# A change to a kernel

A Trainium2 kernel in raw Bass. Each change is traced through the code before it is run; then its result is given, and at the end why.

## The inputs

From the reference program:

~~~python
D_MODEL = 2048
BATCH = 1
SEQ = 256
DEPTH = 1
CHUNK = 64
D_MIX = D_MODEL
NORM_EPS = 1e-6
DSA_WIDTH = D_MIX // 2
DSA_HEAD_DIM = 128
DSA_HEADS = DSA_WIDTH // DSA_HEAD_DIM
IDX_HEADS = 16
IDX_DIM = 64
TOPK_MAX = 256
ROPE_THETA = 10000.0
RWKV_WIDTH = D_MIX - DSA_WIDTH
RWKV_HEAD_DIM = 64
RWKV_HEADS = RWKV_WIDTH // RWKV_HEAD_DIM
DECAY_LORA = 64
AICL_LORA = 64
GATE_LORA = 160
GN_EPS = 64e-5
N_GROUPS = 4
EXPERTS_PER_GROUP = 4
N_EXPERTS = N_GROUPS * EXPERTS_PER_GROUP
TOP_K_IN_GROUP = 2
D_EXPERT = 512
DSA_SPLITS = (DSA_WIDTH, DSA_WIDTH, DSA_WIDTH, IDX_HEADS * IDX_DIM, IDX_DIM, IDX_HEADS)
RWKV_SPLITS = (RWKV_WIDTH, DECAY_LORA, RWKV_WIDTH, RWKV_WIDTH, AICL_LORA, GATE_LORA)
DSA_COLS = sum(DSA_SPLITS)
RWKV_COLS = sum(RWKV_SPLITS)
IN_COLS = DSA_COLS + RWKV_COLS
A_HEADS = 8
A_EXPAND = 128
A_HEAD_V = 128
A_WIDTH = A_HEADS * A_EXPAND
A_CHUNK = 16
B_GROUPS = ((128, 1), (512, 4), (2048, 16))
B_HEADS_PER_GROUP = 4
B_HEAD_DIM = 64
C_WIDTH = 768
def setup_inputs(seed=0):
    out = dict(first_inputs(seed))
    for name, value in second_inputs(seed + 1).items():
        if name != "x":
            out[name + "_2"] = value
    return out
def setup_inputs(seed=0):
    import zlib
    import numpy as np
    out = dict(_drawn_inputs(seed))
    spreads = {}
    factors = {'q_gain': 7.277,
     'k_gain': 8.0,
     'k_k': 22.336,
     'k_a': 3.0,
     'ln_x_w': 6.824,
     'ln_x_b': 26.91,
     'b_route_group': 8.0,
     'b_route_expert': 29.315,
     'rel_bias_2': 49.662,
     'mix_norm_pre_2': 5.194,
     'mix_norm_post_2': 86.251,
     'b_gate_2': 37.926,
     'hgrn_norm_w_2': 53.989,
     'conv_b_2': 64.0,
     'conv_ln_g_2': 200.0,
     'conv_ln_b_2': 200.0,
     'mlp_norm_pre_2': 21.656,
     'mlp_norm_post_2': 88.651,
     'g_ffn': 4.797}
    for name, (base, spread) in spreads.items():
        noise = np.random.default_rng([zlib.crc32(name.encode()), seed]).standard_normal(out[name].shape)
        drawn = base * np.exp(spread * noise) if base else spread * noise
        out[name] = __import__('jax').numpy.asarray(drawn.astype(out[name].dtype))
    for name, factor in factors.items():
        out[name] = (out[name] * factor).astype(out[name].dtype)
    return out
~~~

## The kernel

This version passes the check below. Parts that the changes do not touch are left out, as marked.

~~~python
from contextlib import ExitStack
import numpy as np
import concourse.bass as bass
from concourse import mybir
F32 = mybir.dt.float32
F32R = mybir.dt.float32r
U32 = mybir.dt.uint32
ALU = mybir.AluOpType
ACT = mybir.ActivationFunctionType
AX = mybir.AxisListType
P = 128
D = 2048
S = 256
T = S // P
KT = D // P
RING = 8
FEW = 4
KC = 4
NB = 512
# ... lines 20 to 30 left out
NG, EPG = 4, 4
NE = NG * EPG
FE = 512
SLICES = 16
GH, GK = 8, 128
GW = GH * GK
# ... lines 37 to 75 left out
def rotary(width):
# ... lines 77 to 79 left out
    both = np.stack([np.cos(ang.astype(np.float64)), np.sin(ang.astype(np.float64))])
# ... lines 81 to 104 left out
def over(ap, axis, n):
    a = ap.unsqueeze(axis)
    shape = list(a.shape)
    shape[axis] = n
    return a.broadcast_to(shape)
class Steps:
    def __init__(self, engine, sem):
        self.engine, self.sem, self.n = engine, sem, 0
# ... lines 113 to 117 left out
class Ring:
    def __init__(self, nc, sem, buf):
        self.buf = buf
        self.full = [sem(f"slot{i}_full") for i in range(RING)]
        self.free = [sem(f"slot{i}_free") for i in range(RING)]
        self.loads, self.uses = [0] * RING, [0] * RING
# ... lines 124 to 130 left out
    def first(self, sp, src, slots=RING, begin=0, view=None):
# ... lines 132 to 135 left out
    def rest(self, sp, src, iters, body, slots=RING):
        per, base = body // slots, [n - 1 for n in self.loads]
# ... lines 138 to 142 left out
        for j in range(slots, body):
            ap = src(iters - 1, j)
            self.load(sp, j % slots, ap, base[j % slots] + (iters - 1) * per + j // slots + 1, ap.shape[-1])
        for n in range(slots):
            self.loads[n] = base[n] + iters * per
    def done(self, engine, j, i, body, slots=RING):
        engine.wait_ge(self.free[j % slots], i * (body // slots) + (self.uses[j % slots] + j // slots + 2))
    def used(self, iters, body, slots=RING):
        for n in range(slots):
# ... lines 152 to 163 stand in the diff
        tt = slice(t * P, (t + 1) * P)
        return self.a[0][:, k, tt], self.a[1][:, k, tt]
    def begin_scalar(self, sc, cols=lambda j: NB):
        for q in range(4):
            ks = slice(q * KC, (q + 1) * KC)
            self.nc.scalar.copy(self.a[0][:, ks], self.act[:, ks]).then_inc(self.act_hi, 1)
            if q < 2:
                self.hi(sc, q, 0, cols(q))
# ... lines 172 to 189 left out
    def chunks(self, make, engine, i, first, last, cols=lambda j: NB):
# ... lines 191 to 200 left out
    def hi_half(self, sc, j, half, i, cols=NB):
        ring, slot = self.ring, j % self.slots
        if half == 0:
            sc.wait_ge(ring.full[slot], i * (16 * (self.body // self.slots)) + 16 * (ring.uses[slot] + j // self.slots + 1))
# ... lines 205 to 208 left out
        self.nc.scalar.copy(self.w[0][:, self._half(j, half), :, 0:cols],
                            self.view[:, slot, ks, 0:cols]).then_inc(self.hi_done, 1)
    def hi(self, sc, j, i, cols=NB):
        for half in range(2):
            self.hi_half(sc, j, half, i, cols)
# ... lines 214 to 218 left out
    def lo(self, ve, j, i, cols=NB):
        for half in range(2):
            self.lo_half(ve, j, half, i, cols)
    def use_half(self, pe, j, half, out, parts, k0, first, last, cols=NB, tiles=T, i=0):
# ... lines 223 to 232 left out
        mm.then_inc(self.half_used if half == 0 else self.ring.free[j % self.slots], 1)
    def use(self, pe, j, i, out, parts, k0, first, last, cols=NB, tiles=T):
        if not self.ready:
            pe.wait_ge(self.act_lo, k0 // KC + 1)
        for half in range(2):
            self.use_half(pe, j, half, out, parts, k0, first and half == 0, last and half == 1, cols, tiles, i)
# ... lines 239 to 255 left out
class Chip:
    def __init__(self, nc, ctx, dram):
        self.nc, self.dram = nc, dram
        self.psum = ctx.enter_context(nc.psum_tensor("psum", [P, 8, 512], F32))
        self.const = ctx.enter_context(nc.sbuf_tensor("const", [P, MAIN], F32))
        self.ring = Ring(nc, lambda n: ctx.enter_context(nc.semaphore(n)),
                         ctx.enter_context(nc.sbuf_tensor("ring", [P, RING, KC, NB], F32)))
        self.cols = ctx.enter_context(nc.sbuf_tensor("cols", [P, P], F32))
        self.warm = ctx.enter_context(nc.sbuf_tensor("warm", [P, 1], F32))
    def c(self, name):
        at, n = COL[name]
# ... lines 267 to 269 left out
class Stage:
    def __init__(self, chip, name):
        self.chip, self.name, self.ctx, self.sems = chip, name, ExitStack(), []
    def __enter__(self):
        return self
    def __exit__(self, *error):
        if error[0] is None:
            for sem in self.sems:
# ... lines 278 to 285 stand in the diff
    def steps(self, engine, name):
        return Steps(engine, self.sem(name))
CC = {}
_n = 0
for _k, _r in (("g_mix", KT), ("g_ffn", KT), ("mix_norm_pre_2", KT), ("mlp_norm_pre_2", KT), ("c_2", KT),
# ... lines 291 to 295 left out
    nc, ring, d = chip.nc, chip.ring, chip.dram
# ... lines 297 to 333 left out
class Normed:
    def __init__(self, chip, st, x, y, sums, out, gain, shift=None):
        self.chip, self.x, self.y, self.sums, self.out, self.gain, self.shift = chip, x, y, sums, out, gain, shift
        self.mean, self.rs, self.tmp = (st.sb(f"n_{n}", [P, T]) for n in ("mean", "rs", "tmp"))
        self.dve, self.asked, self.rooted, self.scaled, self.turned, self.left, self.left2 = (
            st.sem(f"n_{n}") for n in ("dve", "asked", "rooted", "scaled", "turned", "left", "left2"))
        self.groups = KT // 2
# ... lines 341 to 350 left out
        at = slice(q * NB, (q + 1) * NB)
# ... lines 352 to 395 left out
class Modulation:
    def __init__(self, chip, ctx):
        nc = chip.nc
        self.chip, self.used, self.loaded, self.left, self.start = chip, 0, 0, 0, 0
        self.row = ctx.enter_context(nc.sbuf_tensor("ada_row", [P, NB], F32))
        self.copied, self.stored = (ctx.enter_context(nc.semaphore(f"ada_{n}")) for n in ("copied", "stored"))
        at = CC["c_2"][0]
        self.c = lambda k: chip.cols[:, at + k:at + k + 1].broadcast_to([P, 32])
        self.bank = lambda part: chip.psum[:, 7]
    def source(self, i, j):
        part, k = divmod(self.loaded + j, KT)
        w = self.chip.dram["w_ada_2"][0]
        return w[k * P:(k + 1) * P, part * D:(part + 1) * D].rearrange("p (b n) -> p b n", n=NB)
    SPARE = 48
    def spares(self, st, tiles, conditioned):
        self.tiles, self.conditioned = tiles, conditioned
# ... lines 412 to 414 left out
    def spare_sync(self, sp):
        for j in range(self.SPARE):
# ... lines 417 to 419 left out
            sp.dma_start(self.tiles[j % 2], self.source(0, j)).then_inc(self.filled[j % 2], 16)
# ... lines 421 to 434 left out
    def spare_scalar(self, sc):
        for part in range(self.SPARE // KT):
            yield self.spare_tick(part * KT + KT - 1) + 1
            sc.wait_ge(self.spent, part * KT + KT)
# ... lines 439 to 442 left out
        ring = self.chip.ring
# ... lines 444 to 446 left out
        ring, n = self.chip.ring, (upto - self.start) // RING
        ring.loads, ring.uses = [x + n - 1 for x in self.loads], [x + n for x in self.uses]
# ... lines 449 to 452 left out
    def use(self, pe, n):
        ring, nc = self.chip.ring, self.chip.nc
        for j in range(self.used, self.used + n):
            part, k = divmod(j, KT)
            if k == 0 and part:
                pe.wait_ge(self.copied, part)
            pe.wait_ge(ring.full[j % RING], 16 * (self.uses[j % RING] + (j - self.start) // RING + 1))
            self.product(pe, j, ring.buf[:, j % RING]).then_inc(ring.free[j % RING], 1)
        self.used += n
# ... lines 462 to 467 left out
    def leave(self, sc):
        last = self.left * KT + KT - 1
        sc.wait_ge(self.chip.ring.free[last % RING], self.uses[last % RING] + (last - self.start) // RING + 2)
# ... lines 471 to 482 left out
def rwkv(chip, mixT, x1, vt, bonus, ada):
    nc, d, bank = chip.nc, chip.dram, chip.psum
# ... lines 485 to 494 left out
    with Stage(chip, "rw") as st:
# ... lines 496 to 512 left out
        low = pool_[:, 10240:10240 + 4 * S].rearrange("p (j s) -> p j s", j=4)
# ... lines 514 to 540 left out
        at = lambda r0, a, n: d["proj1"][r0:r0 + S, DSA_COLS + a:DSA_COLS + a + n].rearrange("(t p) n -> p t n", p=P)
        mu_of = lambda a, n: row(d["rwkv_shift_mix"][:, a:a + n])
        with nc.Block() as block:
# ... lines 544 to 583 left out
            def _(ve):
# ... lines 585 to 638 left out
                wide = lambda n, m: over(over(mask(n), 1, m), 1, 2)
# ... lines 640 to 937 left out
ORDER_OUT = [(0, 0), (0, 1), (1, 0), (1, 1), (0, 2), (0, 3), (1, 2), (1, 3)] + [(b, c) for b in (2, 3) for c in range(KC)]
def mix_output(chip, mixT, x1, vt, bonus, ada, weights, next_weights):
    nc, d, ring, bank = chip.nc, chip.dram, chip.ring, chip.psum
    body, turns_at, spare = len(ORDER_OUT), 3, 8
# ... lines 942 to 946 left out
    last = lambda b: max(j for j, at in enumerate(ORDER_OUT) if at[0] == b)
    spare_slot = lambda n: FEW + n % FEW
    ada.end(72)
    with Stage(chip, "wout") as st:
        split = Split(st, ring, mixT, body, slots=FEW)
        lnr = st.sb("lnr", [P, 2, AW])
        norm, stat, newton = (st.sb(n, [P, T, RH]) for n in ("norm", "stat", "newton"))
        x_in, left, rows_in, dve, centred, squared, asked, rooted, ready, turned, moved = (
            st.sem(n) for n in ("x_in", "left", "rows_in", "dve", "centred", "squared", "asked", "rooted", "ready",
                                "turned", "moved"))
        with nc.Block() as block:
# ... lines 958 to 977 left out
            def _(pe):
                def turn_rows():
                    pe.wait_ge(ready, 1)
# ... lines 981 to 1003 left out
            def _(sc):
                hi = lambda first, end: split.chunks(split.hi, sc, 0, first, end)
# ... lines 1006 to 1025 left out
            def _(ve):
# ... lines 1027 to 1056 left out
                nc.vector.tensor_tensor(sq, y, gate, ALU.mult).then_inc(ready, 1)
# ... lines 1058 to 1060 left out
                for j in range(5, body + 2):
                    if j < body:
                        lo(j, j + 1)
                    if j - 2 in [last(b) for b in range(D // NB)]:
                        if j - 2 == last(0):
                            ve.wait_ge(x_in, 16)
                        leave(ORDER_OUT[j - 2][0])
        ring.used(1, body, FEW)
        for s in range(FEW, RING):
            ring.uses[s] += spare // FEW
# ... lines 1071 to 1076 stand in the diff
    def __init__(self, chip, st):
        self.d = chip.dram
        self.w, self.b = st.sb("w", [P, KT, NG + NE]), st.sb("b", [P, NG + NE])
        self.masks = st.sb("masks", [P, NCONST - RT0])
        self.w_in, self.b_in, self.masks_in = (st.sem(n) for n in ("w_in", "b_in", "masks_in"))
# ... lines 1082 to 1088 left out
def normed_parts(chip, name, x, y, parts, gain, ada, inputs):
    nc, bank = chip.nc, chip.psum
    with Stage(chip, name) as st:
# ... lines 1092 to 1096 left out
        with nc.Block() as block:
# ... lines 1098 to 1126 left out
            def _(pe):
                ada.use(pe, 8)
                pe.wait_ge(scaled, T)
                for g in range(groups):
# ... lines 1131 to 1133 left out
                        k, t = 2 * g + q // T, q % T
                        mm = nc.tensor.transpose(bank[:, g % 4, q * P:(q + 1) * P], y[:, t, k * P:(k + 1) * P],
                                                 chip.c("ident"))
# ... lines 1137 to 1160 stand in the diff
    N = NG + NE
    with Stage(chip, "route") as st:
        w, b, masks, w_in, b_in, masks_in = inputs.w, inputs.b, inputs.masks, inputs.w_in, inputs.b_in, inputs.masks_in
        w_parts = [st.sb(f"w_{n}", [P, KT, N], F32R) for n in ("hi", "lo")]
# ... lines 1165 to 1168 left out
        sel, ep, emax = st.sb("sel", [P, T, EPG]), st.sb("ep", [P, T, EPG]), st.sb("emax", [P, T])
        big, kept, share = st.sb("big", [P, T, 8]), st.sb("kept", [P, T, 8]), st.sb("share", [P, T])
        tmp = st.sb("tmp", [P, T, NG, EPG])
        size, rank, of = st.sb("size", [P, NG]), st.sb("rank", [P, NG]), st.sb("of", [P, NG, NG])
        place, mine, where = st.sb("place", [P, T]), st.sb("mine", [P, T]), st.sb("where", [P, T, NG])
        ahead, orders = st.sb("ahead", [P, T, NG]), st.sb("orders", [P, NG])
        slots = st.sb("slots", [P, T, SLOTS], F32R)
        exact = slots[:].bitcast(F32)
        y_hi, y_lo = (st.sb(f"y_{n}", [P, T, D], F32R) for n in ("hi", "lo"))
# ... lines 1178 to 1188 left out
        with nc.Block() as block:
# ... lines 1190 to 1261 left out
            def _(ve):
# ... lines 1263 to 1338 left out
                for k in range(KT):
                    ve.wait_ge(hi_made, k + 1)
                    for src in (slice(AT[BOTH], SLOTS), slice(0, AT[BOTH])):
                        at = slice(LOW[BOTH], LOW[1]) if src.start else slice(LOW[1], T * SLOTS)
                        ins = nc.vector.scalar_tensor_tensor(rt.slot_parts[:, k, at], gather(k)[:, src], gain[:, k:k + 1],
                                                             rt.slot_parts[:, k, src].bitcast(F32), ALU.mult,
# ... lines 1345 to 1347 left out
                for r in range(1, NG):
                    n, at = CAP[r], (r - 1) * S
                    step(nc.vector.tensor_copy(back[0:n, r - 1], bank[0:n, 3 + at // 512, at % 512:at % 512 + S]))
# ... lines 1351 to 1358 stand in the diff
    last = len(ROUNDS) - 1
    body = len(ROUNDS) * one
    base = lambda s: n_up + s * one
    rank = lambda s: ROUNDS[s][0]
    tiles = lambda s: T if rank(s) == 0 else 1
    rows = lambda s: P if rank(s) == 0 else CAP[rank(s)]
    both = lambda s: rank(s) == BOTH
    wide = lambda s: T * rows(s) if both(s) else rows(s)
    half = CAP[BOTH]
# ... lines 1368 to 1375 stand in the diff
            st.sem(n) for n in ("mod_in", "mod_dve", "mod_turned", "mod_made", "squared"))
        act_done, he_done, turned, heT_hi, heT_lo, added, placed, returned = (
            st.sem(n) for n in ("act_done", "he_done", "turned", "heT_hi", "heT_lo", "added", "placed", "returned"))
        below, gated, upped = (st.sem(n) for n in ("below", "gated", "upped"))
        def parts(s):
            if rank(s) == 0:
                return split.parts
            at, low_at = (slice(x[rank(s)], x[rank(s)] + wide(s)) for x in (AT, LOW))
            if both(s):
                return lambda k, t: (rt.slot_parts[:, k, at], None)
            return lambda k, t: (rt.slot_parts[:, k, at], rt.slot_parts[:, k, low_at])
        def he_parts(s):
            if both(s):
                return lambda k, t: (heT[0][:, k, 0:wide(s)], None)
            return lambda k, t: tuple(x[:, k, t * P:t * P + rows(s)] for x in heT)
        flat = lambda k: bank[:, 4 + k].rearrange("p (k s) -> p k s", k=2)
        one_tile = bank[:, 4].rearrange("p (k s) -> p k s", k=KC)
        with nc.Block() as block:
            @block.sync
            def _(sp):
                chunk = expert_chunk(sp, rt, source)
                sp.wait_ge(ada.stored, 16 * 6)
                sp.dma_start(mod_rows, d["mod"][0:1].rearrange("a (r p) -> (a r) p", p=P)).then_inc(mod_in, 16)
                sp.dma_start(mod_bias, d["b_ada_2"].rearrange("a (r p) -> (a r) p", p=P)).then_inc(mod_in, 16)
                ring.rest(sp, chunk, 1, body)
# ... lines 1401 to 1425 stand in the diff
                    for k in range(KC):
                        for t in range(tiles(s)):
                            at = (k % 2 * T + t if rank(s) == 0 else k) * P
                            mm = nc.tensor.transpose(bank[:, 4 + (k // 2 if rank(s) == 0 else 0), at:at + n],
                                                     he[0:n, t, k * P:(k + 1) * P], chip.c("ident")[0:n, 0:n])
                    mm.then_inc(turned, 1)
                def give_back(s, b, low_bank):
                    r, n = rank(s), wide(s)
                    if b == 0:
                        pe.wait_ge(added, 4 * s + 4)
                        pe.wait_ge(heT_lo, s + 2)
                    if b > 1:
                        pe.wait_ge(returned, 4 * (r - 1) + b - 1)
                    for t in range(T):
                        mm = nc.tensor.matmul(bank[:, low_bank + b % 2 * 2 + t], back[0:n, r - 1, t * P:(t + 1) * P],
# ... lines 1441 to 1461 stand in the diff
                def f(s, j):
                    n = rows(s)
                    ring.done(sc, j, 0, body)
                    if both(s):
                        nc.scalar.copy(he[0:half, 1], bank[half:2 * half, 0]).then_inc(below, 1)
                        return
                    nc.scalar.activation(he[0:n, 0:tiles(s)], bank[0:n, 0:tiles(s)], ACT.Silu).then_inc(act_done, 1)
                def gated_silu(s):
                    sc.wait_ge(gated, ROUNDS[s][1] + 1)
                    nc.scalar.activation(he[0:half, 0], he[0:half, 0], ACT.Silu).then_inc(act_done, 1)
                def below_up(s, j):
                    ring.done(sc, j, 0, body)
                    nc.scalar.copy(he[0:half, 1], bank[half:2 * half, 2]).then_inc(below, 1)
                def turned_hi(s):
                    sc.wait_ge(turned, s + 1)
                    if rank(s) == 0:
                        for k in range(2):
                            ins = nc.scalar.copy(heT[0][:, 2 * k:2 * k + 2], flat(k))
                    else:
                        ins = nc.scalar.copy(heT[0][:, :, 0:rows(s)], one_tile[:, :, 0:rows(s)])
                    ins.then_inc(heT_hi, 1)
                hi(0, 0, 6)
                f(0, 3)
# ... lines 1485 to 1500 stand in the diff
                for b in range(4):
                    sc.wait_ge(returned, 4 * (rank(last - 1) - 1) + b + 1)
# ... lines 1503 to 1508 left out
            def _(ve):
# ... lines 1510 to 1530 left out
                def turned_lo(s):
# ... lines 1532 to 1541 left out
                    ins.then_inc(heT_lo, 1)
                def add(s, b, j):
                    n, cols = wide(s), slice(b * NB, (b + 1) * NB)
                    ring.done(ve, j, 0, body)
                    if rank(s) == 0:
                        if 0 < s < last and ends(s - 1):
                            ve.wait_ge(returned, 4 * (rank(s - 1) - 1) + b + 1)
                        ins = nc.vector.tensor_tensor(x1[:, :, cols], x1[:, :, cols], bank[:, low(s, b):low(s, b) + 2],
                                                      ALU.add)
                    elif ROUNDS[s][1] == 0:
                        ins = nc.vector.tensor_copy(sums[0:n, cols], bank[0:n, low(s, b)])
                    else:
                        ve.wait_ge(added, 4 * s)
                        ins = nc.vector.tensor_tensor(sums[0:n, cols], sums[0:n, cols], bank[0:n, low(s, b)], ALU.add)
                    ins.then_inc(added, 1)
                def give_back(s, b, low_bank):
                    cols, at = slice(b * NB, (b + 1) * NB), low_bank + b % 2 * 2
                    ve.wait_ge(placed, 4 * (rank(s) - 1) + b + 1)
                    if low_bank == 0:
                        ve.wait_ge(added, 4 * last + b + 1)
                    nc.vector.tensor_tensor(x1[:, :, cols], x1[:, :, cols], bank[:, at:at + 2], ALU.add).then_inc(returned, 1)
# ... lines 1563 to 1566 left out
                lo(0, n_up, n_up + 2)
# ... lines 1568 to 1570 left out
                ve.sem_inc(mod_made, 1)
                for part, name in ((1, "mix_norm_pre_2"), (4, "mlp_norm_pre_2")):
                    g, c0 = modc[:, part * KT:(part + 1) * KT], CC[name][0]
# ... lines 1574 to 1589 stand in the diff
                        lo(base(last), 2 + b, 3 + b)
                    add(last, b, base(last) + b)
                    give_back(last - 1, b, 0)
        ring.used(1, body)
def feed_forward(chip, act, out, weights, per, x, squares0, gain, shift, part, post):
    nc, ring, bank, d = chip.nc, chip.ring, chip.psum, chip.dram
# ... lines 1596 to 1598 left out
    n_up = 4
    one = n_up + KC
    body, last = one * per, SLICES - 1
    rounds, left = divmod(last, per)
    pair = lambda b: 4 if b % 2 == 0 else 6
    base = lambda e: n_up + e * one
    at = lambda i, e, step, first: i * (per * step) + (e * step + first)
    with Stage(chip, "mlp") as st:
        split = Split(st, ring, act, body)
        n_sums = st.sb("n_sums", [P, T, 2])
        norm = Normed(chip, st, x, out, n_sums[:], act, gain, shift)
        r_ss, r_rs, r_nt = (st.sb(n, [P, T]) for n in ("r_ss", "r_rs", "r_nt"))
        r_dve, r_asked, r_rooted, r_summed, n_summed, cleared = (
# ... lines 1612 to 1618 stand in the diff
        ss, rs, nt = (st.sb(n, [P, T]) for n in ("ss", "rs", "nt"))
        rows_in, dve, squared, asked, rooted, summed, stored = (
            st.sem(n) for n in ("rows_in", "dve", "squared", "asked", "rooted", "summed", "stored"))
        he_parts = lambda k, t: tuple(x[:, k, t * P:(t + 1) * P] for x in heT)
# ... lines 1623 to 1629 left out
        with nc.Block() as block:
            @block.sync
            def _(sp):
                ring.first(sp, weights, RING, FEW)
                sp.wait_ge(split.act_lo, KT // KC)
# ... lines 1635 to 1645 left out
            def _(pe):
                def up(i, j0):
                    for j in range(n_up):
                        split.use(pe, j0 + j, i, lambda t, j=j: bank[:, 2 * (j // KC) + t], split.parts,
                                  j % KC * KC, j % KC == 0, j % KC == KC - 1)
                def down(i, e, j0):
                    pe.wait_ge(heT_lo, at(i, e, 1, 1))
                    for b in range(4):
                        if b > 0:
                            pe.wait_ge(added, at(i, e, 4, b))
                        split.use(pe, j0 + b, i, lambda t, b=b: bank[:, pair(b) + t], he_parts, 0, True, True)
                def turn_he(i, e):
                    pe.wait_ge(he_done, at(i, e, 1, 3))
                    for k in range(KC):
                        for t in range(T):
                            q = k % 2 * T + t
                            mm = nc.tensor.transpose(bank[:, 4 + k // 2, q * P:(q + 1) * P],
                                                     he[:, t, k * P:(k + 1) * P], chip.c("ident"))
                    mm.then_inc(turned, 1)
                def step(i, e):
                    up(i, base(e))
                    down(i, e, base(e) + n_up)
                    pe.wait_ge(added, at(i, e, 4, 4))
# ... lines 1669 to 1676 left out
            def _(sc):
                hi = lambda i, j0, first, end: split.chunks(split.hi, sc, i, j0 + first, j0 + end)
                def f(i, e, j):
                    ring.done(sc, j, i, body)
                    sc.wait_ge(he_done, at(i, e, 1, 2))
                    nc.scalar.activation(act_[:], bank[:, 0:2], ACT.Relu).then_inc(act_done, 1)
# ... lines 1683 to 1708 left out
                for b in range(D // NB):
                    if b == D // NB - 1:
                        nc.scalar.activation(warm[:], chip.c("ones")[:, 0:1], ACT.Sqrt)
                    sc.wait_ge(added, final + b + 1)
# ... lines 1713 to 1719 left out
            def _(ve):
                lo = lambda i, j0, first, end: split.chunks(split.lo, ve, i, j0 + first, j0 + end)
                def f(i, e):
                    ve.wait_ge(act_done, at(i, e, 1, 2))
                    nc.vector.tensor_tensor(he[:], act_[:], act_[:], ALU.mult).then_inc(he_done, 1)
                def turned_lo(i, e):
# ... lines 1726 to 1730 left out
                    ins.then_inc(heT_lo, 1)
                def add(i, e, b, j):
                    ring.done(ve, j, i, body)
                    ve.wait_ge(added, at(i, e, 4, b + 1))
                    cols = slice(b * NB, (b + 1) * NB)
                    nc.vector.tensor_tensor(out[:, :, cols], out[:, :, cols], bank[:, pair(b):pair(b) + 2],
                                            ALU.add).then_inc(added, 1)
# ... lines 1738 to 1764 left out
                ve.sem_inc(added, 1)
# ... lines 1766 to 1781 left out
                ve.wait_ge(added, final + 4)
# ... lines 1783 to 1798 left out
class Ticks:
    def __init__(self, *parts):
        self.now, self.parts = 0, [[part, next(part)] for part in parts]
# ... lines 1802 to 1807 left out
        while any(due is not None for _, due in self.parts):
            self()
class Rooms:
    def __init__(self, chip, st):
        self.slots = chip.ring.buf[:, FEW:].rearrange("p s k n -> p (s k n)")
        self.work = None
        self.tab, self.most, self.total = st.sb("tab", [BUCKETS + 1, BH]), st.sb("most", [P, 2, 1]), st.sb("total", [P, 2, 1])
# ... lines 1815 to 1820 left out
class BiasRows:
    def __init__(self, chip, st, rooms):
        self.chip = chip
        self.vec = tiled(rooms.flat(0, BH * BVEC), BVEC)
        self.tabw = tiled(rooms.flat(BH * BVEC, BH * P), P)[0:BUCKETS + 1]
        self.hot = tiled(rooms.flat(BH * BVEC + BH * P, len(GROUPS) * BVEC), BVEC)[0:BUCKETS + 1]
        self.tab = rooms.tab
        self.tab_in, self.dve, self.wide, self.made, self.vecs, self.stored = (
            st.sem(n) for n in ("tab_in", "tab_dve", "wide", "bias_made", "vecs", "rows_out"))
# ... lines 1830 to 1838 left out
    def tensor(self, pe):
        yield 4
        pe.wait_ge(self.wide, 1)
# ... lines 1842 to 1847 left out
    def vector(self, ve):
# ... lines 1849 to 1854 left out
        ve.sem_inc(self.wide, 1)
# ... lines 1856 to 1859 left out
class Convolution:
    C0, PAD = 4 * GW + 3 * BW, CK - 1
    TAPS = 11
    def __init__(self, chip, st, rooms, yT, start, stored):
        self.chip, self.start, self.stored = chip, start, stored
# ... lines 1865 to 1885 left out
        for x, at in ((self.a, self.C0), (self.g, self.C0 + CW)):
            sp.dma_start(x, d["proj2"][:, at:at + CW].rearrange("(t p) n -> p t n", p=P)).then_inc(self.ag_in, 16)
    def tensor(self, pe, bias):
        chip, nc, bank = self.chip, self.chip.nc, self.chip.psum
# ... lines 1890 to 1909 left out
        nc, bank = self.chip.nc, self.chip.psum
# ... lines 1911 to 1925 left out
        nc, bank, acc, step = self.chip.nc, self.chip.psum, self.acc, Steps(ve, self.dve)
# ... lines 1927 to 1967 left out
class Recurrence:
    LEVELS, FIRST, EACH = 8, 24, 4
    TURNS = (3, 3, 4, 5, 6, 7, 7, 8)
    def __init__(self, chip, st, rooms, yT, start, stored):
        self.chip, self.yT, self.start, self.stored = chip, yT, start, stored
        heads = lambda a: tiled(a, S)
        wide = lambda a: tiled(a, GW)
# ... lines 1975 to 1980 left out
        self.at, self.at01 = tiled(rooms.flat(2 * W, GH * T * P), P), tiled(rooms.slot(0, 0, GH * P), P)
# ... lines 1982 to 1995 left out
        self.after = start + self.FIRST + self.EACH * self.LEVELS
# ... lines 1997 to 2019 left out
        nc, bank = self.chip.nc, self.chip.psum
        for g, (src, _) in enumerate(self.turns):
# ... lines 2022 to 2062 left out
        nc, bank, step = self.chip.nc, self.chip.psum, Steps(sc, self.act)
# ... lines 2064 to 2071 left out
        for g, (_, dst) in enumerate(self.turns):
# ... lines 2073 to 2112 left out
    def vector(self, ve):
        nc, bank, step = self.chip.nc, self.chip.psum, Steps(ve, self.dve)
        at_, n = CC["hgrn_lb_logits_2"]
        logits = self.chip.cols[:, at_:at_ + n]
        e, lb, la, l1, kT, pre, suf, qh, kh, at = (self.e, self.lb, self.la, self.l1, self.kT, self.pre, self.suf, self.qh,
                                                   self.kh, self.at)
# ... lines 2119 to 2153 left out
        ve.sem_inc(self.ready, 1)
# ... lines 2155 to 2162 left out
        for lvl in range(self.LEVELS):
# ... lines 2164 to 2172 left out
            if lvl < self.LEVELS - 1:
# ... lines 2174 to 2176 left out
                lo, hi = self.halves(suf, lvl)[0], self.halves(pre, lvl)[1]
# ... lines 2178 to 2180 left out
                ve.sem_inc(self.ready, 1)
# ... lines 2182 to 2206 left out
class DilatedAttention:
    EACH = 5
    def __init__(self, chip, st, rooms, yT, start, stored):
        self.chip, self.yT, self.start, self.stored = chip, yT, start, stored
# ... lines 2211 to 2242 left out
        chip, nc, bank, n3 = self.chip, self.chip.nc, self.chip.psum, len(GROUPS)
# ... lines 2244 to 2246 left out
        for g, (src, _) in enumerate(self.turns):
# ... lines 2248 to 2292 left out
        nc, bank, n3 = self.chip.nc, self.chip.psum, len(GROUPS)
        for g, (_, dst) in enumerate(self.turns):
# ... lines 2295 to 2318 left out
        nc, bank, n3, step = self.chip.nc, self.chip.psum, len(GROUPS), Steps(ve, self.dve)
# ... lines 2320 to 2340 left out
SPANS = ((0, GH), (GH, GH + 2), (GH + 2, KT))
def gate_rows(d, g):
    return d["proj1"][1:1 + S, g * NB:(g + 1) * NB].rearrange("(t p) n -> p t n", p=P)
class Merge:
    def __init__(self, chip, st, rooms, yT, part, post):
        self.chip, self.yT, self.post = chip, yT, post
        self.at = slice(part * D, (part + 1) * D)
        self.merged = yT[:].rearrange("p (t k) s -> p t (k s)", t=T)
# ... lines 2349 to 2355 stand in the diff
         self.squared, self.left) = (
            st.sem(f"mg_{n}") for n in ("used", "taken", "dve", "turned", "m_hi", "m_lo", "row_in", "rows_in", "row_made",
                                        "squared", "left"))
    def wide(self, bank):
        return tiled(bank, S)
# ... lines 2361 to 2363 left out
def second_mixers(chip, x1, yT, gain, shift, sums, squares, weights, next_weights):
    nc, ring, d, bank = chip.nc, chip.ring, chip.dram, chip.psum
    n_in = len(BLOCKS)
    body = (WO0 + ROUNDS2) * KC
# ... lines 2368 to 2371 left out
    with Stage(chip, "mx") as st:
        split = Split(st, ring, yT, body, slots=FEW)
# ... lines 2374 to 2378 left out
        rooms.work = early.enter_context(nc.sbuf_tensor("mx_work", [P, n_work], F32))
# ... lines 2380 to 2391 left out
        with nc.Block() as block:
# ... lines 2393 to 2430 left out
            def _(pe):
                tick = Ticks(rows_.tensor(pe), conv.tensor(pe, rows_), hg.tensor(pe, conv), da.tensor(pe, hg))
                def stream(j, n, c, half):
                    gate, width = n >= n_in, cols(j)
# ... lines 2435 to 2446 left out
                def product(j, i, q, half):
                    k = RANGES[q] * KC + half * split.HALF
                    b = next(b for b, (lo, hi) in enumerate(SPANS) if lo <= k < hi)
                    first, last = k == (0, GH, 12)[b], k == (GH - 2, GH, 10)[b]
# ... lines 2451 to 2495 left out
            def _(sc):
# ... lines 2497 to 2523 left out
                for j in range(body):
                    n, c = divmod(j, KC)
                    g = n - n_in + 1
                    for half in range(2):
# ... lines 2528 to 2546 left out
                        if ABC0 < n <= WO0 and c == 1 and half == 1:
# ... lines 2548 to 2550 left out
                            for h in range(2):
                                sc.wait_ge(mg.turned, 2 * i + h + 1)
                                nc.scalar.copy(mg.parts[0][:, 4 * i + 2 * h:4 * i + 2 * h + 2],
                                               mg.wide(bank[:, 6 + h])).then_inc(mg.m_hi, 1)
# ... lines 2555 to 2627 left out
class SparseAttention:
    A, B, C, E = 46, 68, 104, 156
    def __init__(self, chip, st, pool, lent, qkT, mixT, in_dram):
        self.chip, self.mixT, self.in_dram = chip, mixT, in_dram
# ... lines 2632 to 2636 left out
        at = 3 * T * AW
# ... lines 2638 to 2647 left out
        self.ss, self.rs, self.rt = (st.sb(n, [P, 2, T, NH]) for n in ("ss", "rs", "rt"))
# ... lines 2649 to 2694 left out
        src, _ = self.turn_of(g)
# ... lines 2696 to 2700 left out
        nc, bank = self.chip.nc, self.chip.psum
# ... lines 2702 to 2770 left out
    def scalar(self, sc):
        nc, bank = self.chip.nc, self.chip.psum
        keys = lambda t: (t + 1) * P
        wide = lambda b: bank[:, b].rearrange("p (k s) -> p k s", k=2)
# ... lines 2775 to 2857 left out
        nc, bank, step = self.chip.nc, self.chip.psum, Steps(ve, self.dve)
# ... lines 2859 to 2954 left out
def first_stream(chip, pool, sums, qkT, actT, gain, weights, dst, first_row, ada):
    nc, ring, d, bank = chip.nc, chip.ring, chip.dram, chip.psum
    blocks = len(BLOCKS1)
    body = blocks * KC
    rows = dst[first_row:first_row + S].rearrange("(t p) (b n) -> b p t n", p=P, n=W1)
    pair = lambda n: slice(n % 2 * T, n % 2 * T + T)
    tiles = lambda a: a.rearrange("p (t n) -> p t n", t=T)
    flat = ring.buf[:].rearrange("p s k n -> p (s k n)")
    with Stage(chip, "in1") as st:
        split = Split(st, ring, actT, body, slots=FEW, width=W1, view=ring.packed(W1, FEW))
# ... lines 2965 to 3055 left out
    up = d["w_e_up"][0].rearrange("e (c k p) n -> e c p k n", p=P, k=KC)
    down = d["w_e_down"][0].rearrange("e (k p) (b n) -> e b p k n", p=P, n=NB)
    def staggered(i, j, n_up, per):
        one = n_up + KC
# ... lines 3060 to 3079 left out
        is_up, f, q = staggered(i, j, 4, 2)
# ... lines 3081 to 3091 left out
        chip = Chip(nc, ctx, d)
# ... lines 3093 to 3158 left out
~~~

## The check

Each version is built for the chip and then run in the instruction-level simulator with its race detector on. The run must end, and the outputs must be finite and agree with the reference within bounds. A version can fail by a data race, a semaphore race, a deadlock, NaN or inf, wrong values, a read of memory that it has not written, or a refusal by the build. The simulator fills memory that was never written with NaN and refuses most reads of bytes that still belong to an earlier tile.

## Change 1, to the kernel above

~~~diff
--- before.py
+++ after.py
@@ -152,12 +152,12 @@
             self.uses[n] += iters * body // slots
 class Split:
     HALF = KC // 2
-    def __init__(self, stage, ring, act, body, ready=None, slots=RING, width=NB, view=None):
+    def __init__(self, stage, ring, act, body, ready=None, slots=RING, width=NB, view=None, align=512):
         self.view = ring.buf if view is None else view
         self.ring, self.act, self.body, self.nc = ring, act, body, stage.chip.nc
         self.ready, self.slots = ready is not None, slots
-        self.w = [stage.sb(f"w_{n}", [P, 4, self.HALF, width], F32R) for n in ("hi", "lo")]
-        self.a = ready if self.ready else [stage.sb(f"a_{n}", [P, KT, S], F32R) for n in ("hi", "lo")]
+        self.w = [stage.sb(f"w_{n}", [P, 4, self.HALF, width], F32R, align) for n in ("hi", "lo")]
+        self.a = ready if self.ready else [stage.sb(f"a_{n}", [P, KT, S], F32R, align) for n in ("hi", "lo")]
         self.hi_done, self.lo_done, self.half_used, self.act_hi, self.act_lo = (
             stage.sem(n) for n in ("hi_done", "lo_done", "half_used", "act_hi", "act_lo"))
     def parts(self, k, t):
@@ -278,8 +278,8 @@
                 self.chip.nc.gpsimd.sem_clear(sem)
                 self.chip.nc.release_semaphore(sem)
         return self.ctx.__exit__(*error)
-    def sb(self, name, shape, dt=F32):
-        return self.ctx.enter_context(self.chip.nc.sbuf_tensor(f"{self.name}_{name}", shape, dt))
+    def sb(self, name, shape, dt=F32, align=32):
+        return self.ctx.enter_context(self.chip.nc.sbuf_tensor(f"{self.name}_{name}", shape, dt, align_bytes=align))
     def sem(self, name):
         self.sems.append(self.chip.nc.alloc_semaphore(f"{self.name}_{name}"))
         return self.sems[-1]
@@ -1071,6 +1071,7 @@
         ada.used += spare
 CAP, AT = (0, P, 86, 64), (0, 0, P, P + 86)
 SLOTS = AT[3] + CAP[3]
+PITCH, ALIGN = 280, 64
 BOTH = 3
 LOW = (0, SLOTS + CAP[3], SLOTS + CAP[3] + P, SLOTS)
 class RouteInputs:
@@ -1137,24 +1138,21 @@
                     mm.then_inc(turned, 1)
 class Routing:
     def __init__(self, ctx, nc):
-        sb = lambda n, s, dt=F32: ctx.enter_context(nc.sbuf_tensor(f"rt_{n}", s, dt))
-        self.parts = [sb(f"a_{n}", [P, KT, S], F32R) for n in ("hi", "lo")]
-        self.slot_parts = sb("s", [P, KT, T * SLOTS], F32R)
+        sb = lambda n, s, dt=F32, align=32: ctx.enter_context(nc.sbuf_tensor(f"rt_{n}", s, dt, align_bytes=align))
         self.order = sb("order", [P, NG], mybir.dt.int32)
         self.share, self.slot_share = sb("share", [P, T, EPG]), sb("slot_share", [P, NG, EPG])
+        self.parts = [sb(f"a_{n}", [P, KT, S], F32R, ALIGN) for n in ("hi", "lo")]
+        self.slot_parts = sb("s", [P, KT, T * PITCH], F32R)
 def expert_chunk(sp, rt, source):
-    n_up, one, last = 8, 12, len(ROUNDS) - 1
+    n_up, one = 8, 12
     group = [sp.value_load(rt.order[0:1, r:r + 1], min_val=0, max_val=NG - 1) for r in range(NG)]
     def chunk(i, j):
-        s, q = divmod(j - n_up, one)
-        if s < 0:
-            s, q = 0, j
-        elif s < last and q < n_up:
+        s, at = divmod(j - n_up, one)
+        is_up, q = order_of(s)[at] if s >= 0 else UP[j]
+        if is_up:
             s = s + 1
-        else:
-            q = q if s == last else q - n_up
-            return source(2, group[ROUNDS[s][0]] * EPG + ROUNDS[s][1], q)
-        return source(q // KC, group[ROUNDS[s][0]] * EPG + ROUNDS[s][1], q % KC)
+            return source(q // KC, group[ROUNDS[s][0]] * EPG + ROUNDS[s][1], q % KC)
+        return source(2, group[ROUNDS[s][0]] * EPG + ROUNDS[s][1], q)
     return chunk
 def route(chip, y, rt, back, gain, ada, inputs, source):
     nc, d, bank = chip.nc, chip.dram, chip.psum
@@ -1351,8 +1349,15 @@
                     step(nc.vector.tensor_copy(rt.slot_share[0:n, r], bank[0:n, 1, r * EPG:(r + 1) * EPG]))
                 n, at = CAP[BOTH], (BOTH - 1) * S
                 step(nc.vector.tensor_copy(back[n:2 * n, BOTH - 1], bank[0:n, 3 + at // 512, at % 512:at % 512 + S]))
-ROUNDS = ((1, 0), (1, 1), (1, 2), (1, 3), (0, 0), (2, 0), (2, 1), (2, 2),
-          (2, 3), (0, 1), (3, 0), (3, 1), (0, 2), (3, 2), (3, 3), (0, 3))
+ROUNDS = ((1, 0), (1, 1), (1, 2), (1, 3), (2, 0), (2, 1), (2, 2), (2, 3),
+          (3, 0), (0, 0), (3, 1), (0, 1), (3, 2), (0, 2), (3, 3), (0, 3))
+UP, DOWN = [(True, q) for q in range(8)], [(False, b) for b in range(4)]
+APART = UP + DOWN
+MIXED = UP[0:2] + DOWN[0:1] + UP[2:5] + DOWN[1:2] + UP[5:8] + DOWN[2:4]
+def order_of(s):
+    if s == len(ROUNDS) - 1:
+        return DOWN
+    return MIXED if {ROUNDS[s][0], ROUNDS[s + 1][0]} == {0, BOTH} else APART
 def experts(chip, x1, rt, back, he, sums, ada, mod, modc, squares, source, next_weights):
     nc, ring, bank, d = chip.nc, chip.ring, chip.psum, chip.dram
     n_up, one = 8, 12
@@ -1368,8 +1373,8 @@
     low = lambda s, b: (4 if b % 2 == 0 else 6) if rank(s) == 0 else 4 + b
     ends = lambda s: rank(s) > 0 and ROUNDS[s][1] == EPG - 1
     with Stage(chip, "moe") as st:
-        split = Split(st, ring, None, body, ready=rt.parts)
-        heT = [st.sb(f"heT_{n}", [P, KC, S], F32R) for n in ("hi", "lo")]
+        split = Split(st, ring, None, body, ready=rt.parts, align=ALIGN)
+        heT = [st.sb(f"heT_{n}", [P, KC, S], F32R, ALIGN) for n in ("hi", "lo")]
         n_mod = 6 * KT
         mod_rows, mod_bias = (mod[0:n_mod, n * P:(n + 1) * P] for n in range(2))
         mod_in, mod_dve, mod_turned, mod_made, squared = (
@@ -1401,25 +1406,24 @@
                 ring.first(sp, next_weights, FEW)
             @block.tensor
             def _(pe):
-                def up(s, j0, ended=None):
-                    for j in range(n_up):
-                        split.use(pe, j0 + j, 0, lambda t, j=j: bank[0:wide(s), 2 * (j // KC) + t], parts(s),
-                                  j % KC * KC, j % KC == 0, j % KC == KC - 1, tiles=tiles(s))
-                        if ended is not None and j % 2:
-                            give_back(ended, j // 2, 4)
-                def down(s, j0, ended=None, behind=None):
-                    pe.wait_ge(heT_lo, s + 1)
-                    for b in range(4):
-                        if behind is not None and b == (1 if rank(s) == 0 else 2):
-                            pe.wait_ge(returned, 4 * rank(behind))
-                        if b == 1 and s:
-                            pe.wait_ge(added, 4 * s)
-                        if b > 1 and rank(s) == 0:
-                            pe.wait_ge(added, 4 * s + b - 1)
-                        split.use(pe, j0 + b, 0, lambda t, b=b: bank[0:wide(s), low(s, b) + t], he_parts(s), 0, True, True,
-                                  tiles=tiles(s))
-                        if ended is not None:
-                            give_back(ended, b, 0)
+                def up(s, q, j):
+                    split.use(pe, j, 0, lambda t: bank[0:wide(s), 2 * (q // KC) + t], parts(s),
+                              q % KC * KC, q % KC == 0, q % KC == KC - 1, tiles=tiles(s))
+                def down(s, b, j, ended=None):
+                    if b == 0:
+                        pe.wait_ge(heT_lo, s + 1)
+                        if ended is not None and s < last:
+                            pe.wait_ge(returned, 4 * rank(ended) - 1)
+                        if s == 0:
+                            pe.wait_ge(mod_made, 1)
+                    if ended is not None and s < last and b == (1 if rank(s) == 0 else 2):
+                        pe.wait_ge(returned, 4 * rank(ended))
+                    if b == 1 and s:
+                        pe.wait_ge(added, 4 * s)
+                    if b > 1 and rank(s) == 0:
+                        pe.wait_ge(added, 4 * s + b - 1)
+                    split.use(pe, j, 0, lambda t: bank[0:wide(s), low(s, b) + t], he_parts(s), 0, True, True,
+                              tiles=tiles(s))
                 def turn_he(s):
                     n = rows(s)
                     pe.wait_ge(he_done, s + 1)
@@ -1441,21 +1445,25 @@
                                               sums[0:n, b * NB:(b + 1) * NB], start=True, stop=True)
                     mm.then_inc(placed, 1)
                 split.begin_tensor(pe)
-                up(0, 0)
+                for q in range(n_up):
+                    up(0, q, q)
                 turn_he(0)
                 pe.wait_ge(mod_dve, 1)
                 nc.tensor.transpose(bank[:, 7, 0:n_mod], mod_rows, chip.c("ident")[0:n_mod, 0:n_mod]).then_inc(mod_turned, 1)
-                for s in range(last):
+                for s in range(last + 1):
                     ended = s - 1 if s and ends(s - 1) else None
-                    up(s + 1, base(s), ended)
-                    if ended is not None:
-                        pe.wait_ge(returned, 4 * rank(ended) - 1)
-                    if s == 0:
-                        pe.wait_ge(mod_made, 1)
-                    down(s, base(s) + n_up, behind=ended)
-                    pe.wait_ge(added, 4 * s + (3 if rank(s) == 0 else tiles(s + 1)))
-                    turn_he(s + 1)
-                down(last, base(last), last - 1)
+                    for at, (is_up, q) in enumerate(order_of(s)):
+                        if is_up:
+                            up(s + 1, q, base(s) + at)
+                        else:
+                            down(s, q, base(s) + at, ended)
+                        if ended is not None and s < last and is_up and q % 2:
+                            give_back(ended, q // 2, 4)
+                        if s == last:
+                            give_back(ended, q, 0)
+                    if s < last:
+                        pe.wait_ge(added, 4 * s + (3 if rank(s) == 0 else tiles(s + 1)))
+                        turn_he(s + 1)
             @block.scalar
             def _(sc):
                 hi = lambda j0, first, end: split.chunks(split.hi, sc, 0, j0 + first, j0 + end)
@@ -1485,16 +1493,16 @@
                 hi(0, 6, n_up + 2)
                 for s in range(last):
                     turned_hi(s)
-                    hi(base(s), 2, 6)
-                    f(s + 1, base(s) + 3)
-                    if both(s + 1):
-                        hi(base(s), 6, 7)
-                        gated_silu(s + 1)
-                        hi(base(s), 7, n_up + 2)
-                        below_up(s + 1, base(s) + n_up - 1)
-                        hi(base(s), n_up + 2, one + 2)
-                    else:
-                        hi(base(s), 6, one + 2)
+                    order = order_of(s)
+                    gate_at, up_at = order.index(UP[KC - 1]), order.index(UP[n_up - 1])
+                    for at in range(one):
+                        hi(base(s), at + 2, at + 3)
+                        if at == gate_at:
+                            f(s + 1, base(s) + at)
+                        if both(s + 1) and at == gate_at + 1:
+                            gated_silu(s + 1)
+                        if both(s + 1) and at == up_at:
+                            below_up(s + 1, base(s) + at)
                 turned_hi(last)
                 hi(base(last), 2, KC)
                 chip.warm_root()
@@ -1574,16 +1582,17 @@
                     step(nc.vector.scalar_tensor_tensor(g, g, 1.0, chip.cols[:, c0:c0 + KT], ALU.add, ALU.mult))
                 for s in range(last):
                     turned_lo(s)
-                    for b in range(4):
-                        lo(base(s), 2 + 2 * b, 4 + 2 * b)
-                        if s and ends(s - 1):
-                            give_back(s - 1, b, 4)
-                        if b == 1 and both(s + 1):
+                    ended = s - 1 if s and ends(s - 1) else None
+                    for at, (is_up, q) in enumerate(order_of(s)):
+                        lo(base(s), at + 2, at + 3)
+                        if ended is not None and is_up and q % 2:
+                            give_back(ended, q // 2, 4)
+                        if both(s + 1) and (is_up, q) == UP[KC - 1]:
                             gate_sum(s + 1)
-                    f(s + 1)
-                    for b in range(4):
-                        lo(base(s), n_up + 2 + b, n_up + 3 + b)
-                        add(s, b, base(s) + n_up + b)
+                        if (is_up, q) == UP[n_up - 1]:
+                            f(s + 1)
+                        if not is_up:
+                            add(s, q, base(s) + at)
                 turned_lo(last)
                 for b in range(4):
                     if b < 2:
@@ -1612,7 +1621,7 @@
             st.sem(n) for n in ("r_dve", "r_asked", "r_rooted", "r_summed", "n_summed", "cleared"))
         half_row = lambda h: slice(h * (D // 2), (h + 1) * (D // 2))
         act_, he = st.sb("act", [P, T, FE]), st.sb("he", [P, T, FE])
-        heT = [st.sb(f"heT_{n}", [P, KC, S], F32R) for n in ("hi", "lo")]
+        heT = [st.sb(f"heT_{n}", [P, KC, S], F32R, 512) for n in ("hi", "lo")]
         act_done, he_done, turned, heT_hi, heT_lo, added = (
             st.sem(n) for n in ("act_done", "he_done", "turned", "heT_hi", "heT_lo", "added"))
         weight, squares, warm = st.sb("weight", [P, D]), st.sb("squares", [P, T, D // NB]), st.sb("warm", [P, 1])
@@ -2349,7 +2358,7 @@
         one = T * NB
         self.gate = [[tiled(rooms.slot(0, (3 * n + b) * one, one), NB) for b in range(3)] for n in range(2)]
         self.row, self.bias, self.weight = (rooms.slot(0, at, D) for at in (6 * one, 0, 3 * one))
-        self.parts = [st.sb(f"m_{n}", [P, KT, S], F32R) for n in ("hi", "lo")]
+        self.parts = [st.sb(f"m_{n}", [P, KT, S], F32R, 512) for n in ("hi", "lo")]
         self.junk = st.sb("junk", [P, NB])
         self.gates_in = [st.sem(f"gates_in{n}") for n in range(2)]
         (self.used, self.taken, self.dve, self.turned, self.m_hi, self.m_lo, self.row_in, self.rows_in, self.row_made,
~~~

### Trace

1. Hunks, in order.
- `Split` gains `align=512`, passed to `w` and `a`.
- `Stage.sb` gains `align=32` and passes `align_bytes`.
- New constants `PITCH, ALIGN = 280, 64`.
- `Routing` reorders its allocations and widens `slot_parts` to `T * PITCH`. `expert_chunk` takes its stream from `order_of`.
- `ROUNDS` is reordered: rank 2 moves to rounds 4..7, and ranks 3 and 0 alternate over rounds 8..15. `UP`, `DOWN`, `APART`, `MIXED` and `order_of` are new.
- `experts` passes `align` to `split` and `heT`.
- The tensor queue's `up` and `down` become one-chunk functions on banks 0..3 and 4..7. The waits on `returned`, `mod_made` and `heT_lo` move into `down`, and the main loop follows `order_of(s)`.
- The scalar and vector loops follow `order_of(s)` chunk by chunk.
- `heT` in the mlp stage and `parts` in `Merge` get an alignment of 512.

2. Does `slot_parts` still hold every column? `SLOTS` = 128 + 86 + 64 = 278, so `T * SLOTS` = 556 and `T * PITCH` = 560. `LOW` = (0, 342, 470, 278), and rank 2's low part ends at 470 + 86 = 556. The printed writer uses `slice(LOW[1], T * SLOTS)`, 342 to 556, which is 214 = `AT[BOTH]` columns. Columns 556..559 are named by no printed reader. Growth is 16 × 4 × 4 = 256 bytes per partition. The allocations behind the full space total are left out, so that sum cannot be formed.

3. Do names resolve in time? `UP` and `order_of` are module names that stand below `expert_chunk`, but they are looked up when `chunk` is called, so they exist by then. The removed local `last` has no remaining use in that function. In the tensor block `last` is the one of `experts`, 15.

4. Does the weight stream match its consumers? `body` = 16 × 12 = 192. For j = 0..7, s = -1 and `UP[j]` gives up chunks of round 0. For j = 8, s = 0 and at = 0: an up chunk of round 1. For j = 106, j - 8 = 98, s = 8 and at = 2: `MIXED[2]` is `(False, 0)`, the first down chunk of round 8. For j = 188..191, s = 15 and `DOWN` gives b = 0..3. The tensor queue uses `base(s) + at` with the same table, so the stream agrees.

5. Do scalar and vector prepare chunks in the same sequence? Both do `at + 2`, and `at` ends at 11, so each round prepares through the second chunk of the next. For `MIXED`, `order.index(UP[3])` is 4 and `order.index(UP[7])` is 9. The scalar `f` falls at 4, `gated_silu` at 5 and `below_up` at 9. The vector `gate_sum` falls at 4 and `f` at 9. The body of `gate_sum` is left out.

6. Are the down banks free when written? Round 9 has rank 0, so b = 0 writes banks 4 and 5, and b = 1 writes 6 and 7 after `added` reaches 36, every add of round 8. For b = 2, `added` must be 37, which covers the read of banks 4 and 5 for b = 0. `turn_he(10)` waits for 36 + 3 = 39, so b = 2 has left banks 4 and 5. These reuses are ordered by semaphores.

7. Can round 0 stall on `mod_made`? `down` waits for it at s = 0, b = 0. Round 0 uses `APART`, and vector runs `ve.sem_inc(mod_made, 1)` before its round loop. Its only printed tensor partner, `mod_turned`, is issued before that loop too. No circular dependence shows.

8. Rounds that follow the end of a rank: `ends` holds at s - 1 = 3 (rank 1), 7 (rank 2) and 14 (rank 3). Round 4 has rank 2, and so does round 5, hence `APART`. The tensor queue issues `give_back(3, 0..3, 4)` after q = 1, 3, 5, 7, all before `down(4, 0)`. That one waits for `returned` ≥ 4·1 - 1 = 3, which vector can supply. After b = 3, `returned` becomes 4.

9. Which order does round 8 use? `ROUNDS[8]` is (3, 0) and `ROUNDS[9]` is (0, 0), so the set is {0, 3} = {0, BOTH}, and `order_of(8)` returns `MIXED`: U0 U1 D0 U2 U3 U4 D1 U5 U6 U7 D2 D3. `ROUNDS[7]` is (2, 3), so `ends(7)` is true and `ended` = 7.

10. Tensor queue in round 8:
- at = 0: `up(9, 0, 104)`.
- at = 1: `up(9, 1, 105)`, then q is odd, so `give_back(7, 0, 4)`. It waits for `added` ≥ 32 and `heT_lo` ≥ 9, both obtainable: vector finished round 7 and runs `turned_lo(8)` first. It then increments `placed` to 5.
- at = 2: `down(8, 0, 106, 7)`. With b = 0 it executes `pe.wait_ge(returned, 4 * rank(ended) - 1)`, that is `returned` ≥ 4·2 - 1 = 7.

11. Can `returned` reach 7 there? The printed increment is vector's `give_back`, `.then_inc(returned, 1)`. Rank 1 left it at 4. In round 8, vector at at = 1 runs `give_back(7, 0, 4)` with `placed` ≥ 4·1 + 0 + 1 = 5, which makes `returned` 5. Value 6 needs `give_back(7, 1, 4)`, at q = 3 (at = 4), with `placed` ≥ 6. Value 7 needs b = 2, at q = 5 (at = 7), with `placed` ≥ 7.

12. Who raises `placed` to 6? Only the tensor `give_back(7, 1, 4)`, called after `up` with q = 3, at at = 4 of the same tensor stream. That lies behind the wait at at = 2. The tensor queue waits for 7 while two of the increments need its own later matmuls. Vector cannot even pass at = 2: `add(8, 0, 106)` contains `ring.done`, which needs chunk 106 used by the blocked `down`.

13. Does another path raise `returned`? Round 15's give-backs come later. The scalar block only waits on `returned` in printed lines. In the former code all four give-backs ran inside `up(s + 1, base(s), ended)` before the wait for `4 * rank(ended) - 1`; the mixed order breaks that premise. The wait has no dependence on data or timing.

14. Remaining place: in round 15, `s < last` is false, so neither `returned` wait in `down` is taken, and `give_back(14, q, 0)` follows each down chunk. For b > 1 it waits for `returned` ≥ 8 + b - 1, supplied by the earlier vector return. No similar cycle appears there.

15. Weighing: the hunks for alignment, pitch and stream order show no printed fault, though the complete space total is unseen. The cycle in round 8 is certain on every schedule: tensor needs `returned` = 7 with only 5 reachable. The forecast is a deadlock at `down(8, 0)`.

Verdict before the run: it deadlocks (chance of passing: 3 in 100).

### Result

The version deadlocked.

~~~text
DeadlockException: Deadlock detected!
simulate(): machine quiescent with 19 timeline(s) still parked — deadlock:
  core 0 I-11756: parked on SemWait { wait: SyncWait { sync_type: semaphore, id: 143, ant_name: Some("moe_returned"), wait_mode: sem_ge_imm, wait_value: Some(7), wait_reg: None }, receive_overhead_ns: 12 }
  core 0 I-14038: parked on SemWait { wait: SyncWait { sync_type: semaphore, id: 128, ant_name: Some("moe_half_used"), wait_mode: sem_ge_imm, wait_value: Some(109), wait_reg: None }, receive_overhead_ns: 8 }
  core 0 I-15104: parked on SemWait { wait: SyncWait { sync_type: semaphore, id: 126, ant_name: Some("moe_hi_done"), wait_mode: sem_ge_imm, wait_value: Some(217), wait_reg: None }, receive_overhead_ns: 7 }
[cut]
~~~

## Trying a fix

Steps 10 to 12 found this fault: I-11756, parked on `moe_returned` for 7, is the wait in `down(8, 0)`. The other two waits, `moe_half_used` 109 and `moe_hi_done` 217 = 2 × 108 + 1, are likely scalar and vector preparing chunk 108. The message is cut.

~~~diff
--- before.py
+++ after.py
@@ -1358,4 +1358,6 @@
     if s == len(ROUNDS) - 1:
         return DOWN
+    if ROUNDS[s - 1][0] > 0 and ROUNDS[s - 1][1] == EPG - 1:
+        return APART
     return MIXED if {ROUNDS[s][0], ROUNDS[s + 1][0]} == {0, BOTH} else APART
 def experts(chip, x1, rt, back, he, sums, ada, mod, modc, squares, source, next_weights):
~~~

Round 8 follows (2, 3), so it now takes `APART`: all four give-backs precede `down(8, 0)`, and `returned` can reach 7 and then 8. Every queue reads the same table, so chunk counts stay equal, and rounds 9 to 14 stay `MIXED`. At s = 0 the index -1 names (0, 3), which is harmless. The risk is a race or a wrong order in rounds 9 to 15, which the deadlock hid; their printed waits on banks 4 to 7, `sums` and `x1` hold. Chance of passing: 85 in 100.

The patched version passed the check.

The run confirms that round 8 on `APART` removes the deadlock and that no second fault stood behind it for the check; the patched version was not run on a chip. The patch cures the fault and gives up the mixed order in round 8 alone, while rounds 9 to 14 keep `MIXED`. A `ROUNDS` order in which no mixed round follows a rank's last round could also serve, but was not tried. The tries' link of two waits to chunk 108 rests partly on left-out lines of `Split`.

## Why change 1 failed

The deciding rule comes from the code: an in-order stream cannot wait for what it issues later. Before the change, `up(s + 1, base(s), ended)` issued all four give-backs ahead of the wait, which protected it. A chip would hang too; the Trainium skill's page "Debugging Trainium Hangs" lists unsatisfiable semaphore waits as a cause. No chip run is shown.

The trace in hindsight. The forecast before the first run was right. Step 9 found that round 8 is `MIXED` with a rank just ended, and steps 10 to 12 decided the case; these hold. Step 1 has one slip that nothing rests on: the `heT_lo` wait, and the `returned` wait for `4 * rank(behind)`, already stood in `down`; only the `mod_made` wait and the wait for `4 * rank(ended) - 1` moved into it. Step 12 holds vector at round 8's third entry by `ring.done` in `add`; the `lo` call ahead of it fits the parked `hi_done` wait. The space total of step 2 and the body of `gate_sum` in step 5 rested on left-out lines; the patched version passed with both unchanged. Step 14's round 15 is likewise unchanged in that version.

To carry over. When a schedule moves one engine's work ahead of other work it used to follow, check each semaphore wait that moves along: count how many increments depend on instructions the same engine issues only after the wait, especially in the round where two special cases coincide.
